# A change to a kernel

A Trainium2 kernel in raw Bass. Each change is traced through the code before it is run; then its result is given, and at the end why.

## The inputs

From the reference program:

~~~python
D_MODEL = 1024
BATCH = 1
SEQ = 256
DEPTH = 1
HEAD_DIM = 64
DIL_GROUPS = ((128, 1), (512, 4), (2048, 16))
DIL_HEADS_PER_GROUP = 4
DIL_HEADS = DIL_HEADS_PER_GROUP * len(DIL_GROUPS)
DIL_OUT = DIL_HEADS_PER_GROUP * HEAD_DIM
SB_HEADS = 8
SB_OUT = SB_HEADS * HEAD_DIM
ROPE_THETA = 500000.0
ROPE_DIMS = HEAD_DIM // 4
Q_BLOCK = 128
N_EXPERTS = 32
TOP_K = 4
D_EXPERT = D_MODEL
SWIGLU_ALPHA = 1.702
SWIGLU_LIMIT = 7.0
MOE_BLOCK = 256
NORM_EPS = 1e-6
NEG_INF = -1e30
IN_COLS = 3 * DIL_HEADS * HEAD_DIM + 3 * SB_HEADS * HEAD_DIM + 2 * D_MODEL
kernel_name = "hybrid_dilated_stickbreaking_moe_layer"
_drawn_inputs = setup_inputs
def setup_inputs(seed: int = 0) -> dict:
    key = jax.random.key(seed)
    ks = jax.random.split(key, 24)
    def normal(k, shape, scale):
        return jax.random.normal(k, shape, jnp.float32) * scale
    L, D, E, F = DEPTH, D_MODEL, N_EXPERTS, D_EXPERT
    positions = (jnp.arange(SEQ, dtype=jnp.int32)[None, :]
                 + jax.random.randint(ks[2], (BATCH, 1), 0, 4096, dtype=jnp.int32))
    return {
        "x": normal(ks[0], (BATCH, SEQ, D), 1.0),
        "c": normal(ks[1], (BATCH, D), 1.0),
        "positions": positions,
        "ada_w": normal(ks[3], (L, D, 6 * D), D ** -0.5),
        "ada_b": normal(ks[4], (L, 6 * D), 0.01),
        "norm_mix_pre": 1.0 + normal(ks[5], (L, D), 0.05),
        "norm_mix_post": 1.0 + normal(ks[6], (L, D), 0.05),
        "norm_ffn_pre": 1.0 + normal(ks[7], (L, D), 0.05),
        "norm_ffn_post": 1.0 + normal(ks[8], (L, D), 0.05),
        "w_in": normal(ks[9], (L, D, IN_COLS), D ** -0.5),
        "w_branch_a": normal(ks[10], (L, DIL_OUT, D), DIL_OUT ** -0.5),
        "w_branch_b": normal(ks[11], (L, SB_OUT, D), SB_OUT ** -0.5),
        "w_out": normal(ks[12], (L, D, D), D ** -0.5),
        "w_router": normal(ks[13], (L, D, E), D ** -0.5),
        "b_router": normal(ks[14], (L, E), 0.01),
        "w_up": normal(ks[15], (L, E, D, 2 * F), D ** -0.5),
        "b_up": normal(ks[16], (L, E, 2 * F), 0.01),
        "w_down": normal(ks[17], (L, E, F, D), F ** -0.5),
        "b_down": normal(ks[18], (L, E, D), 0.01),
    }
def setup_inputs(seed=0):
    import zlib
    import numpy as np
    out = dict(_drawn_inputs(seed))
    spreads = {}
    factors = {'b_up': 8.0, 'b_down': 8.0}
    for name, (base, spread) in spreads.items():
        noise = np.random.default_rng([zlib.crc32(name.encode()), seed]).standard_normal(out[name].shape)
        drawn = base * np.exp(spread * noise) if base else spread * noise
        out[name] = __import__('jax').numpy.asarray(drawn.astype(out[name].dtype))
    for name, factor in factors.items():
        out[name] = (out[name] * factor).astype(out[name].dtype)
    return out
~~~

## The kernel

This version passes the check below. Parts that the changes do not touch are left out, as marked.

~~~python
from contextlib import ExitStack
import numpy as np
import concourse.bass as bass
from concourse import mybir
ALU = mybir.AluOpType
ACT = mybir.ActivationFunctionType
F32 = mybir.dt.float32
I32 = mybir.dt.int32
AX_X = mybir.AxisListType.X
ds = bass.ds
P = 128
D = 1024
KT = D // P
T = 256
TT = T // P
HD = 64
NG, SLOTS = 3, 4
DIL_W = NG * SLOTS * HD
SB_H = 8
SB_W = SB_H * HD
QA, KA, VA = 0, DIL_W, 2 * DIL_W
QB = 3 * DIL_W
KB, VB = QB + SB_W, QB + 2 * SB_W
GA = QB + 3 * SB_W
GB = GA + D
HALF = 8
E = 32
TOPK = 4
F = 1024
FT = F // P
LIMIT, ALPHA = 7.0, 1.702
EPS = 1e-6
SCALE = HD ** -0.5
NEG = -1e30
CW = 512
RING = 6
PASSES = [[(4, 0)], [(2, 0)], [(2, 0), (4, 64)], [(1, 0)],
          [(1, 0), (4, 128)], [(1, 0), (2, 128)], [(1, 0), (1, 128)]]
CLASS_FROM = [33, 65, 97, 129, 161, 193]
NC = len(PASSES)
HALVES = [1, 1, 1, 1, 2, 2, 2]
TURN_BANKS = [[6], [4], [4, 5], [4, 6], [4, 5, 6], [4, 5, 6], [4, 5, 6, 7]]
GATHER_BANKS = [(5, 7), (6, 7), (7, 6), (5, 7), (4, 5), (4, 5), (4, 5)]
EXTRA_BANKS = (4, 5, 6, 4)
DOWN_BANKS = [[[4]], [[5]], [[4], [5]], [[4, 6]], [[4, 5], [6]], [[4, 5], [6]], [[4, 5], [6, 7]]]
MAX_U, MAX_T, MAX_D = 8, 4, 4
TRI = 384
def up_units(k):
    out = []
    for h in range(HALVES[k]):
        bank = 4
        for p, (G, _) in enumerate(PASSES[k]):
            each = 2 * F // HALVES[k] // G
            w = min(CW, each)
            for j in range(each // w):
                cols_ = [h * F + g * each + j * CW for g in range(G)]
                out.append((h, p, bank, w, cols_, h * each // 2 + j * CW // 2))
                bank += 1
    return out
def down_tiles(k, p):
    G = PASSES[k][p][0]
    parts = HALVES[k]
    each = KT // parts // G
    place = {}
    for h in range(parts):
        for g in range(G):
            for r in range(each):
                place[h * (KT // parts) + g * each + r] = (h * each + r, g)
    return [place[i] for i in range(FT)]
C_ID = 0
C_EPS = C_ID + P
C_SEL = C_EPS + 1
C_FREQ = C_SEL + 1
C_FIRST = C_FREQ + HALF
C_ONE, C_LE, C_GE, C_ST, C_NG, C_IOTA = (C_FIRST + i * P for i in range(6))
C_MASK = C_IOTA + T
C_I32 = C_MASK + NG * P + NG * T
C_I64 = C_I32 + P
C_STACK = C_I64 + P
C_W = C_STACK + E
R_ADAB, R_G = 0, 48
R_C = R_G + 4 * KT
R_N = R_C + KT
# ... lines 84 to 93 left out
    at = C_MASK
    for tt in range(TT):
# ... lines 96 to 108 left out
def two_pi_parts():
    a = np.float32(6.28125)
    b = np.float32(np.round((2 * np.pi - float(a)) * 2.0 ** 20) / 2.0 ** 20)
    return float(a), float(b), float(np.float32(2 * np.pi - float(a) - float(b)))
class Units:
    def __init__(self, full, free):
        self.full, self.free, self.count, self.place = full, free, [0] * 8, {}
    def add(self, name, bank):
        self.place[name] = (bank, self.count[bank])
        self.count[bank] += 1
    def bank(self, name):
        return self.place[name][0]
    def wait_free(self, eng, name):
        b, n = self.place[name]
        if not isinstance(n, int) or n > 0:
            eng.wait_ge(self.free[b], n)
    def wait_full(self, eng, name):
        b, n = self.place[name]
        eng.wait_ge(self.full[b], n + 1)
    def wait_read(self, eng, name):
        b, n = self.place[name]
        eng.wait_ge(self.free[b], n + 1)
def layer_kernel(nc, a, out):
    ctx = ExitStack()
    with ctx:
        def sb(name, width, dt=F32, rows=P):
            return ctx.enter_context(nc.sbuf_tensor(name, [rows, width], dt))
        def sem(name):
            return ctx.enter_context(nc.semaphore(name))
# ... lines 138 to 140 left out
        hT = sb("hT", KT * T)
# ... lines 142 to 144 left out
        grow = sb("grow", D)
        b_down_sb = sb("b_down_sb", D, rows=E)
# ... lines 147 to 151 left out
        small = sb("small", 96)
# ... lines 153 to 164 left out
        def slot(g):
            s = g % RING
            return ring[:, s * KT * CW:(s + 1) * KT * CW]
        def chunk(g, width=CW, kt=KT):
            return slot(g)[:, 0:kt * width].rearrange("p (k n) -> p k n", k=kt)
# ... lines 170 to 172 left out
        def region(at, shape):
            n = int(np.prod(shape))
            v = arena[:, at:at + n]
            if len(shape) == 2:
                v = v.rearrange("p (x y) -> p x y", x=shape[0])
            elif len(shape) == 3:
                v = v.rearrange("p (x y z) -> p x y z", x=shape[0], y=shape[1])
            return v
# ... lines 181 to 189 left out
        brw = region(2048, (4, T))
        h2 = region(8192, (TT, D))
        XT = region(2048, (KT, T))
        hid = region(4096, (2, F))
        hidT = region(6144, (2, F))
        Y = hid
        S = region(10240, (TT, T))
        Sg = region(10752, (2, TT * P))
        GT = region(11264, (2, T))
        GTg = {4: hT[:, 0:4 * T].rearrange("p (g t) -> p g t", g=4),
               2: hT[:, 4 * T:6 * T].rearrange("p (g t) -> p g t", g=2)}
        xw = region(11776, (8, T))
        pick = yaT[:, :].rearrange("p (c m) -> p c m", c=4)
        lg = region(13824, (8, TT * E))
        posm = region(14336, (TT, E + 1))
        gate = region(14336 + 2 * (E + 1), (TT, E + 1))
        top = region(14336 + 4 * (E + 1), (TT, 8))
        posm2 = region(14336 + 4 * (E + 1) + 16, (TT, E + 1))
        posm64 = region(0, (TT, E + 1))
        gT = region(14592, (T,))
        lpT = region(10240, (T,))
        row2 = region(4096, (D,))
        def junk(tt):
            return arena[:, 8192 + tt * D:8192 + (tt + 1) * D]
        diag1 = hT[:, 0:D]
        diag2 = region(2048, (D,))
        psum = ctx.enter_context(nc.psum_tensor("psum", [P, 8 * 512], F32))
        ps = [psum[:, b * 512:(b + 1) * 512] for b in range(8)]
        bank_full = [sem(f"bank_full{b}") for b in range(8)]
        bank_free = [sem(f"bank_free{b}") for b in range(8)]
        slot_full = [sem(f"slot_full{s}") for s in range(RING)]
        ld_cst, ld_rows, ld_x, ld_pos, ld_small = map(sem, (
            "ld_cst", "ld_rows", "ld_x", "ld_pos", "ld_small"))
        xn_ready, ec_ready, silu_ready, ang_ready, rope_ready = map(sem, (
            "xn_ready", "ec_ready", "silu_ready", "ang_ready", "rope_ready"))
        rot_done, pick_ready, sb_na, sb_e, sb_ln = map(sem, (
            "rot_done", "pick_ready", "sb_na", "sb_e", "sb_ln"))
        sb_sp, sb_l, sb_w, dl_max, dl_exp = map(sem, (
            "sb_sp", "sb_l", "sb_w", "dl_max", "dl_exp"))
        dl_p, sig_ready, merged_ready, diag_ready, x1_ready = map(sem, (
            "dl_p", "sig_ready", "merged_ready", "diag_ready", "x1_ready"))
        x1n_ready, sel_ready, lexp_ready, lmax_ready, gate_ready = map(sem, (
            "x1n_ready", "sel_ready", "lexp_ready", "lmax_ready", "gate_ready"))
        cls_ready, s_ready, g_ready, sg_ready = map(sem, (
            "cls_ready", "s_ready", "g_ready", "sg_ready"))
        m_ready, act_ready, acc_done, out_ready, stored = map(sem, (
            "m_ready", "act_ready", "acc_done", "out_ready", "stored"))
        rms_ready, sq_ready = map(sem, (
            "rms_ready", "sq_ready"))
        up_full, up_read, dn_full, dn_read, ht_full, ht_read, gt_full, gt_read, xg_full, xg_read = map(sem, (
            "up_full", "up_read", "dn_full", "dn_read", "ht_full", "ht_read", "gt_full", "gt_read",
            "xg_full", "xg_read"))
        up_tile = [sem(f"up_tile{i}") for i in range(KT)]
        dn_tile = [sem(f"dn_tile{i}") for i in range(FT // 2)]
        up_used, dn_used, gt_zero = sem("up_used"), sem("dn_used"), sem("gt_zero")
        xe_full, xe_read = sem("xe_full"), sem("xe_read")
        chain = sem("chain")
        front = []
        where = {}
        def add_chunk(name, src, kt=KT, width=CW):
            where[name] = len(front)
            front.append((src.rearrange("(k p) n -> p k n", p=P), kt, width))
        ada = a["ada_w"][0]
        w_in = a["w_in"][0]
        for m in range(4):
            add_chunk(f"ada{m}", ada[:, m * CW:(m + 1) * CW])
        for name, c0 in (("sbq", QB), ("sbk", KB), ("sbv", VB), ("qk0", 0), ("qk1", CW), ("qk2", 2 * CW), ("va0", VA)):
            add_chunk(name, w_in[:, c0:c0 + CW])
        add_chunk("va1", w_in[:, VA + CW:VA + DIL_W], KT, DIL_W - CW)
        for m in range(4):
# ... lines 260 to 268 left out
        NF = len(front)
        un = Units(bank_full, bank_free)
# ... lines 271 to 302 left out
        for dh in range(2):
# ... lines 304 to 328 left out
        def up_weights(kk):
            return slot(NF + kk // 2)[:, kk % 2 * 2 * F:(kk % 2 + 1) * 2 * F]
        def down_weights(kk):
            return slot(NF + 4 + kk // 4)[:, kk % 4 * D:(kk % 4 + 1) * D]
        def by_class(eng, cls, body, tag, root):
            only = [eng.engine]
            nc.br_cmp(cls, 0, f"{tag}_near", f"{tag}_rare1", "IS_EQ", engines=only)
            for k in range(1, NC):
                nc.switch_bb(f"{tag}_rare{k}", parent=root)
                if k < NC - 1:
                    nc.br_cmp(cls, k, f"{tag}_far{k}", f"{tag}_rare{k + 1}", "IS_EQ", engines=only)
                else:
                    nc.br(f"{tag}_far{k}", engines=only)
            with nc.body(f"{tag}_near", parent=root, valid_engines=only):
                body(0)
                nc.br(f"{tag}_done", engines=only)
            nc.switch_bb(f"{tag}_done", parent=root)
            def others():
                for k in range(1, NC):
                    with nc.body(f"{tag}_far{k}", parent=root, valid_engines=only):
                        body(k)
                        nc.br(f"{tag}_done", engines=only)
                    yield k
            return others()
# ... lines 353 to 369 left out
        def _(sp):
            rows = small_rows
            for r, name, count in ((R_C, "c", KT), (R_ADAB, "ada_b", 48), (R_G, "norm_mix_pre", KT),
                                   (R_G + KT, "norm_mix_post", KT), (R_G + 2 * KT, "norm_ffn_pre", KT),
                                   (R_G + 3 * KT, "norm_ffn_post", KT)):
                sp.dma_start(rows[r:r + count, :], a[name][0].rearrange("(k p) -> k p", p=P)).then_inc(ld_rows, 16)
            sp.dma_start(cst[:, 0:C_FIRST], a["cst"][:, 0:C_FIRST]).then_inc(ld_cst, 16)
            sp.dma_start(x3, a["x"][0].rearrange("(t p) d -> p t d", p=P)).then_inc(ld_x, 16)
            for g, (src, kt, width) in enumerate(front):
                if g >= RING:
                    sp.wait_ge(*released[names[g - RING]])
                sp.dma_start(chunk(g, width, kt), src).then_inc(slot_full[g % RING], 16)
            def up_load(e, kk):
                src = a["w_up"][0][ds(e, 1), kk * P:(kk + 1) * P, :]
                sp.dma_start(up_weights(kk), src.rearrange("e p n -> p (e n)")).then_inc(up_tile[kk], 16)
            def down_load(e, j):
                to = slot(NF + 4 + j // 2)[:, j % 2 * 2 * D:(j % 2 + 1) * 2 * D].rearrange("p (k n) -> p k n", k=2)
                src = a["w_down"][0][ds(e, 1), j * 2 * P:(j + 1) * 2 * P, :]
                sp.dma_start(to, src.rearrange("e (k p) n -> p (e k) n", p=P)).then_inc(dn_tile[j], 16)
            for kk in range(KT):
                if kk % 2 == 0:
                    sp.wait_ge(*released[names[NF + kk // 2 - RING]])
                up_load(0, kk)
            for j in range(FT // 2):
                if j % 2 == 0:
                    sp.wait_ge(*released[names[NF + 4 + j // 2 - RING]])
                down_load(0, j)
            with sp.Fori(1, E) as e:
                for kk in range(KT):
                    if kk < KT - 2:
                        sp.wait_ge(up_used, (KT - 2) * e - (KT - 2) + kk + 1)
                    elif kk == KT - 2:
                        sp.wait_ge(up_full, MAX_U * e)
                    up_load(e, kk)
                for j in range(FT // 2):
                    if j < FT // 2 - 1:
                        sp.wait_ge(dn_used, (FT // 2 - 1) * e - (FT // 2 - 1) + j + 1)
                    else:
                        sp.wait_ge(dn_full, MAX_D * e)
                    down_load(e, j)
            for tt in range(TT):
                sp.wait_ge(out_ready, 2 * (tt + 1))
                sp.dma_start(out[0, tt * P:(tt + 1) * P, :], xn3[:, tt, :]).then_inc(stored, 16)
            sp.wait_ge(stored, 16 * TT)
        @block.tensor
        def _(pe):
            def arrived(name):
                g = where[name]
                pe.wait_ge(slot_full[g % RING], 16 * (g // RING + 1))
                return g
            def fill(name, steps):
                un.wait_free(pe, name)
                for s in steps:
                    ins = pe.matmul(s[0], s[1], s[2], start=s[3], stop=s[4], skip_group_check=True)
                ins.then_inc(bank_full[un.bank(name)], 1)
            def turn(name, pairs):
                un.wait_free(pe, name)
                for o, i_, idn in pairs:
                    ins = pe.transpose(o, i_, idn)
                ins.then_inc(bank_full[un.bank(name)], 1)
            def bank(name):
                return ps[un.bank(name)]
            def tok_unit(name, w, tt, width=CW, col=0, last=True, first=True):
                o = bank(name)[:, col:col + width]
                return [(o, hT3[:, k, tt * P:(tt + 1) * P], w[:, k, 0:width], k == 0, k == KT - 1) for k in range(KT)]
            def chan_unit(name, w, m0):
                r = []
                for m in range(2):
                    c0 = (m0 + m) * P
                    r += [(bank(name)[:, m * T:(m + 1) * T], w[:, k, c0:c0 + P], hT3[:, k, :], k == 0, k == KT - 1)
                          for k in range(KT)]
                return r
            def ada_part(unit, ms, rows_sb):
                def rows(m):
                    name = f"ar{m}"
                    w = chunk(arrived(f"ada{m}"))
                    fill(name, [(bank(name)[32 * (k % 4):32 * (k % 4) + 32, :], silu_rep[:, k * 32:(k + 1) * 32],
                                 w[:, k, :], k < 4, k >= 4) for k in range(KT)])
                def columns(n, m):
                    un.wait_read(pe, f"ar{m}")
                    if n == 0:
                        un.wait_free(pe, unit)
                    for q in range(4):
                        ins = pe.matmul(bank(unit)[:, 4 * n + q:4 * n + q + 1],
                                        rows_sb[:, m % 2 * CW + q * P:m % 2 * CW + (q + 1) * P],
                                        cst[:, C_SEL:C_SEL + 1], start=True, stop=True, skip_group_check=True)
                    return ins
                pe.wait_ge(silu_ready, 1)
                for n, m in enumerate(ms):
                    rows(m)
                    if n:
                        columns(n - 1, ms[n - 1])
                columns(len(ms) - 1, ms[-1]).then_inc(bank_full[un.bank(unit)], 1)
            pe.wait_ge(ld_cst, 16)
            pe.wait_ge(ld_rows, 96)
# ... lines 465 to 472 left out
            for n in ("sbq", "sbk"):
                g = arrived(n)
                for m in range(2):
                    steps = chan_unit(f"{n}{m}", chunk(g), 2 * m)
                    if n == "sbq" and m == 0:
                        un.wait_free(pe, "sbq0")
                        for k in range(KT - 1):
                            if k % 2 == 0:
                                un.wait_read(pe, f"hT{k // 2}")
                            pe.matmul(steps[k][0], steps[k][1], steps[k][2], start=k == 0, stop=False,
                                      skip_group_check=True)
# ... lines 484 to 489 left out
            def sb_head(h):
                r = slice(h % 2 * HD, h % 2 * HD + HD)
                return sbT[r, h // 2, :], sbT[r, 4 + h // 2, :]
            def sb_scores(h):
                if h == 0:
                    for n in ("sbv0", "sbv1"):
                        un.wait_read(pe, n)
                q, k = sb_head(h)
                z = bank(f"z{h}")
                fill(f"z{h}", [(z[:, 0:T], k[:, 0:P], q, True, True),
                               (z[:, T:TRI], k[:, P:T], q[:, P:T], True, True)])
            def sb_sums(h):
                pe.wait_ge(sb_sp, h + 1)
                sp_ = sbw[:, 6 + h % 2, :]
                c = bank(f"c{h}")
                fill(f"c{h}", [(c[:, 0:T], tri_ge, sp_[:, 0:T], True, False),
                               (c[:, P:T], ones, sp_[:, T:TRI], False, True),
                               (c[:, T:TRI], tri_ge, sp_[:, T:TRI], True, True)])
            def sb_out(h):
                pe.wait_ge(sb_w, h + 1)
                w = sbw[:, 4 + h % 2, :]
                v = [vtok[:, tt, DIL_W + h * HD:DIL_W + (h + 1) * HD] for tt in range(TT)]
                name = f"sbo{h // 2}"
                if h % 2 == 0:
                    un.wait_free(pe, name)
                o = bank(name)[h % 2 * HD:h % 2 * HD + HD, :]
                pe.matmul(o[:, 0:T], v[0], w[:, 0:T], start=True, stop=False, skip_group_check=True)
                ins = pe.matmul(o[:, P:T], v[1], w[:, T:TRI], start=False, stop=True, skip_group_check=True)
                if h % 2:
                    ins.then_inc(bank_full[un.bank(name)], 1)
# ... lines 520 to 541 left out
            def gate_unit(n):
                cname = f"gate{n // 2}"
                g = arrived(cname)
                fill(f"g{n}", chan_unit(f"g{n}", chunk(g), 2 * (n % 2)))
            def dil_head(i, g):
                h = g * SLOTS + i
                r = slice(h % 2 * HD, h % 2 * HD + HD)
                return qkT[r, h // 2, :], qkT[r, 6 + h // 2, :]
# ... lines 550 to 586 left out
            for m in range(KT):
                b = bank(f"br{m}")
                fill(f"br{m}", [(b[:, 0:T], wa[:, k, m * P:(m + 1) * P],
                                        yaT[:, k * T:(k + 1) * T], k == 0, k == 1) for k in range(2)] +
                            [(b[:, T:2 * T], wb[:, k, m * P:(m + 1) * P],
                              ybT[:, k * T:(k + 1) * T], k == 0, k == 3) for k in range(4)])
            def y_unit(tt, dh):
                w = chunk(arrived(f"wo{dh}"))
                n = f"y{tt}{dh}"
                fill(n, [(bank(n)[:, :], merged[:, k, tt * P:(tt + 1) * P], w[:, k, :], k == 0, k == KT - 1)
                         for k in range(KT)])
# ... lines 598 to 600 left out
            ada_part("ada_b", range(4, 10), grow)
            def spread(unit, n, dg, half):
                pe.wait_ge(diag_ready, n)
                fill(unit, [(bank(unit)[:, :], ones, dg[:, half * 512:(half + 1) * 512], True, True)])
# ... lines 605 to 622 left out
            def turn_back(tt):
                for hf in range(2):
                    n = f"hb{tt}{hf}"
                    turn(n, [(bank(n)[:, k * P:(k + 1) * P], hT3[:, 4 * hf + k, tt * P:(tt + 1) * P], ident)
                             for k in range(4)])
            turn_back(0)
            un.wait_read(pe, "lpart")
            fill("logit", [s for tt in range(TT) for s in
                           [(ps[3][:, tt * E:(tt + 1) * E], lpT[:, tt * P:(tt + 1) * P], cst[:, C_STACK:C_STACK + E],
                             True, False),
                            (ps[3][:, tt * E:(tt + 1) * E], cst[0:1, C_ONE:C_ONE + P], b_router_sb[0:1, :],
                             False, True)]])
            turn_back(1)
            pe.wait_ge(sel_ready, 1)
            sel = lg[:, 2, :]
            fill("rank", [(ps[1][:, 0:E], tri_le, sel[:, 0:E], True, True),
                          (ps[1][:, E:2 * E], ones, sel[:, 0:E], True, False),
                          (ps[1][:, E:2 * E], tri_le, sel[:, E:2 * E], False, True),
                          (ps[1][:, 2 * E:3 * E], ones, sel[:, 0:E], True, False),
                          (ps[1][:, 2 * E:3 * E], ones, sel[:, E:2 * E], False, True)])
            spread("grow2a", 2, diag2, 0)
            spread("grow2b", 2, diag2, 1)
            pe.wait_ge(gate_ready, 1)
            turn("gateT", [(ps[2][0:E, tt * P:(tt + 1) * P], gate[:, tt, 0:E], ident) for tt in range(TT)])
            un.wait_read(pe, "gateT")
            for b in range(4):
                tt, dh = b // 2, b % 2
                un.wait_free(pe, f"acc{b}")
                pe.matmul(ps[b][:, :], gT[0:E, tt * P:(tt + 1) * P], b_down_sb[:, dh * 512:(dh + 1) * 512],
                          start=True, stop=True, skip_group_check=True)
            for n in ("hb00", "hb01", "hb10", "hb11"):
                un.wait_read(pe, n)
            un.wait_read(pe, "grow2a")
            un.wait_read(pe, "grow2b")
            pe.wait_ge(cls_ready, 1)
            def gather(b, q, first, end):
                for i in range(2):
                    for tt in range(TT):
                        ins = pe.matmul(ps[b][:, i * T:i * T + end - first], h2[:, tt, (2 * q + i) * P:(2 * q + i + 1) * P],
                                        S[:, tt, first:end], start=(tt == 0), stop=(tt == 1), skip_group_check=True)
                return ins
            def gathers(banks, i):
                for kk in range(4 * i, 4 * i + 4):
                    for tt in range(TT):
                        ins = pe.matmul(ps[banks[i]][:, kk % 4 * P:(kk % 4 + 1) * P],
                                        h2[:, tt, kk * P:(kk + 1) * P], S[:, tt, 0:P],
                                        start=(tt == 0), stop=(tt == 1), skip_group_check=True)
                ins.then_inc(xg_full, 1)
            pe.wait_ge(s_ready, 1)
            gathers(GATHER_BANKS[-1], 0)
            gathers(GATHER_BANKS[-1], 1)
            def body(e, k):
                passes, units = PASSES[k], up_units(k)
                n_u, n_t, n_d = len(units), len(TURN_BANKS[k]), sum(map(len, DOWN_BANKS[k]))
                two = HALVES[k] == 2
# ... lines 678 to 697 left out
                def up_bias(u):
                    _, p, b, w, firsts, _ = units[u]
                    G, _ = passes[p]
                    if b == 7:
                        pe.wait_ge(gt_read, e + 1)
                    for g, c0 in enumerate(firsts):
                        pe.matmul(ps[b][g * P // G:(g + 1) * P // G, 0:w], pick[:, c0 // CW, 0:P // G],
                                  bup[:, c0 % CW:c0 % CW + w], start=True, stop=False, skip_group_check=True)
                def up_step(u, kk):
                    _, p, b, w, firsts, _ = units[u]
                    G, t0 = passes[p]
                    wt = up_weights(kk)
                    for g, c0 in enumerate(firsts):
                        ins = pe.matmul(ps[b][g * P // G:(g + 1) * P // G, 0:w], XT[:, kk, t0:t0 + P // G],
                                        wt[:, c0:c0 + w], start=False, stop=kk == KT - 1, skip_group_check=True)
                    return ins
                for h in range(HALVES[k]):
                    mine = [u for u in range(n_u) if units[u][0] == h]
                    release = h == HALVES[k] - 1
                    for u in mine:
                        if h:
                            pe.wait_ge(up_read, acts + u - len(mine) + 1)
                        up_bias(u)
                    last = KT if len(mine) == 1 else KT - 2
                    for kk in range(last):
# ... lines 723 to 728 left out
                        elif release and kk < KT - 2:
                            ins.then_inc(up_used, 1)
                    if last < KT:
                        if h == 0:
# ... lines 733 to 738 left out
                def turn_four(i):
                    at = 0
                    for p, (G, _) in enumerate(passes):
                        blocks = KT // G
                        for c in range(-(-blocks // 4)):
                            if at == i:
                                b = ps[TURN_BANKS[k][i]]
                                lo, hi = 4 * c, min(4 * c + 4, blocks)
                                u = max(u for u in range(n_u) if units[u][1] == p and units[u][5] < hi * P)
                                pe.wait_ge(act_ready, acts + (n_u if two else u + 1))
                                for q in range(lo, hi):
                                    ins = pe.transpose(b[:, (q - lo) * P:(q - lo + 1) * P],
# ... lines 751 to 753 left out
                if not two:
                    pe.wait_ge(s_ready, e + 2)
                    pe.wait_ge(gt_read, e + 1)
                if k == 0 or k == 1:
                    gathers(GATHER_BANKS[k], 0)
# ... lines 759 to 765 left out
                elif k == 3:
# ... lines 767 to 769 left out
                    gathers(GATHER_BANKS[k], 1)
                else:
                    for i in range(n_t):
                        turn_four(i)
                pe.wait_ge(ht_read, MAX_T * e + MAX_T)
                for kk in range(FT):
                    if kk % 2 == 0:
                        pe.wait_ge(dn_tile[kk // 2], 16 * e + 16)
                    for p, (G, _) in enumerate(passes):
                        M, W = P // G, D // G
                        q, of = down_tiles(k, p)[kk]
                        for d, b in enumerate(DOWN_BANKS[k][p]):
                            w = min(W, CW)
                            for g in range(G):
                                ins = pe.matmul(ps[b][g * M:(g + 1) * M, 0:w],
                                                hidT[:, p, q * P + of * M:q * P + (of + 1) * M],
                                                down_weights(kk)[:, g * W + d * CW:g * W + d * CW + w],
                                                start=kk == 0, stop=kk == FT - 1, skip_group_check=True)
                            if kk == FT - 1:
                                ins.then_inc(dn_full, 1)
                    if kk % 2 and kk < FT - 1:
                        ins.then_inc(dn_used, 1)
                pe.wait_ge(dn_read, MAX_D * e + MAX_D)
                for p, (G, _) in enumerate(passes):
                    W = D // G
                    for g in range(G):
                        for tt in range(TT):
                            gates_ = (GT[:, p, :] if G == 1 else GTg[G][:, g, :])[:, tt * P:(tt + 1) * P]
                            for c0 in range(g * W, (g + 1) * W, min(W, CW)):
                                w = min(W, CW)
                                ins = pe.matmul(ps[2 * tt + c0 // CW][:, c0 % CW:c0 % CW + w], gates_,
                                                Y[:, p, c0 - g * W:c0 - g * W + w],
                                                start=False, stop=True, skip_group_check=True)
                ins.then_inc(acc_done, 1)
                if two:
                    pe.wait_ge(s_ready, e + 2)
                    gathers(GATHER_BANKS[k], 0)
                    gathers(GATHER_BANKS[k], 1)
            experts(pe, "pe", lambda e, root: [by_class(pe, pe.value_load(cls_i[0:1, ds(e, 1)]), lambda k: body(e, k), "pe", root)])
        @block.scalar
        def _(act):
            for tt in range(TT):
# ... lines 812 to 814 left out
            n_sq = [0]
            def root_mean_square(src, tt, dst, junk):
                n_sq[0] += 1
                act.activation(junk, src, ACT.Square, accum_out=small[:, dst + tt:dst + tt + 1]).then_inc(sq_ready, 1)
                act.wait_ge(sq_ready, n_sq[0])
                act.activation(small[:, dst + tt:dst + tt + 1], small[:, dst + tt:dst + tt + 1], ACT.Sqrt,
                               scale=1.0 / D, bias=cst[:, C_EPS:C_EPS + 1]).then_inc(rms_ready, 1)
            act.wait_ge(ld_cst, 16)
            for tt in range(TT):
                root_mean_square(x3[:, tt, :], tt, 18, qk[:, tt, 0:D])
            un.wait_read(act, "rows")
            act.activation(small[:, 8:16], cols[:, R_C:R_C + KT], ACT.Exp, scale=-1.0).then_inc(ec_ready, 1)
            act.wait_ge(ang_ready, 1)
            act.activation(rope[:, 4 * 16:6 * 16], rope[:, 2 * 16:4 * 16], ACT.Sin).then_inc(rope_ready, 1)
            def copy_out(name, dst, src=None):
                un.wait_full(act, name)
                b = ps[un.bank(name)]
                ins = act.activation(dst, b[:, :] if src is None else src, ACT.Copy)
                ins.then_inc(bank_free[un.bank(name)], 1)
            def two(ap):
                return ap.rearrange("p a b -> p (a b)")
            def ada_rows(ms, to):
                for m in ms:
                    copy_out(f"ar{m}", to[:, m % 2 * CW:(m % 2 + 1) * CW])
# ... lines 839 to 843 left out
            act.dma_start(b_router_sb[:, :], a["b_router"]).then_inc(ld_small, 16)
            act.dma_start(b_down_sb[:, :], a["b_down"][0]).then_inc(ld_small, 16)
            for m in range(2):
                copy_out(f"sbq{m}", two(sbT[:, 2 * m:2 * m + 2, :]))
# ... lines 848 to 851 left out
            def sb_exp(h):
                act.wait_ge(sb_na, h + 1)
                act.activation(sbw[:, 2 + h % 2, :], sbw[:, h % 2, :], ACT.Exp).then_inc(sb_e, 1)
                act.wait_ge(sb_e, h + 1)
                act.activation(sbw[:, h % 2, :], sbw[:, 2 + h % 2, :], ACT.Ln, bias=1.0).then_inc(sb_ln, 1)
            def sb_weights(h):
                act.wait_ge(sb_l, h + 1)
                act.activation(sbw[:, 4 + h % 2, :], sbw[:, 8 + h % 2, :], ACT.Exp).then_inc(sb_w, 1)
            def sb_copy(p):
                copy_out(f"sbo{p}", ybT[:, p * T:(p + 1) * T], ps[un.bank(f"sbo{p}")][:, 0:T])
# ... lines 862 to 878 left out
            def gate_copy(n):
                copy_out(f"g{n}", two(gates[:, 2 * n:2 * n + 2, :]))
# ... lines 881 to 900 left out
            for tt in range(TT):
                for dh in range(2):
                    un.wait_full(act, f"y{tt}{dh}")
                root_mean_square(psum[:, 2 * tt * 512:(2 * tt + 2) * 512], tt, 38, junk(tt))
                if tt == 1:
# ... lines 906 to 917 left out
            act.wait_ge(x1_ready, 4)
            copy_out("grow2a", grow[:, 0:512])
            copy_out("grow2b", grow[:, 512:D])
            copy_out("gateT", gT[0:E, :], ps[un.bank("gateT")][0:E, 0:T])
            def extra_out(q, n):
                return act.activation(XT[:, 2 * q:2 * q + 2, P:n],
                                      ps[EXTRA_BANKS[q]][:, :].rearrange("p (i t) -> p i t", i=2)[:, :, 0:n - P],
                                      ACT.Copy)
            def tokens_out(banks, i):
                act.activation(XT[:, 4 * i:4 * i + 4, 0:P], ps[banks[i]][:, :].rearrange("p (k t) -> p k t", k=4),
                               ACT.Copy).then_inc(xg_read, 1)
            act.wait_ge(cls_ready, 1)
            for i in range(2):
                act.wait_ge(xg_full, i + 1)
                tokens_out(GATHER_BANKS[-1], i)
            act.wait_ge(gt_zero, 1)
            def body(e, k):
                passes, units = PASSES[k], up_units(k)
                n_u = len(units)
                two = HALVES[k] == 2
                n = passes[-1][1] + P // passes[-1][0]
                act.wait_ge(gt_full, e + 1)
                act.sem_inc(sg_ready, MAX_U - n_u) if n_u < MAX_U else None
                if not two:
                    act.sem_inc(xe_read, 4)
                for p, (G, _) in enumerate(passes):
                    for g in range(G):
                        r = slice(g * P // G, (g + 1) * P // G)
                        ins = act.activation(GT[:, p, :] if G == 1 else GTg[G][r, g, :],
                                             ps[7][r, p * T:(p + 1) * T], ACT.Copy)
                ins.then_inc(gt_read, 1)
                if two:
                    for q in range(4):
                        act.wait_ge(xe_full, 4 * e + q + 1)
                        extra_out(q, n).then_inc(xe_read, 1)
                for u, (_, _, _, w, _, _) in enumerate(units):
                    act.wait_ge(g_ready, MAX_U * e + MAX_U - n_u + u + 1)
                    act.activation(xw[:, 4 + u % 2, 0:w // 2], xw[:, u % 2, 0:w // 2], ACT.Sigmoid,
                                   scale=ALPHA).then_inc(sg_ready, 1)
                for i in range(2):
                    act.wait_ge(xg_full, 2 * e + i + 3)
                    tokens_out(GATHER_BANKS[k], i)
            experts(act, "act",
                    lambda e, root: [by_class(act, act.value_load(cls_i[0:1, ds(e, 1)]), lambda k: body(e, k), "act", root)])
            act.wait_ge(acc_done, E)
            for tt in range(TT):
                root_mean_square(psum[:, 2 * tt * 512:(2 * tt + 2) * 512], tt, 46, junk(tt))
        @block.vector
        def _(v):
            n_chain = [0]
            def link(ins):
                n_chain[0] += 1
                ins.then_inc(chain, 1)
                v.wait_ge(chain, n_chain[0])
            def rstd(dst, n):
                v.wait_ge(rms_ready, 2 * n)
                link(v.reciprocal(dst, dst))
# ... lines 975 to 1012 left out
            def mod_part(unit, m0, m1):
                un.wait_full(v, unit)
                ins = v.tensor_tensor(mod[:, m0:m1], ps[un.bank(unit)][:, 0:m1 - m0], cols[:, m0:m1], ALU.add)
                ins.then_inc(bank_free[un.bank(unit)], 1)
                un.wait_read(v, unit)
            def scale_cols(dst, m0, gain):
                link(v.scalar_tensor_tensor(out=small[:, dst:dst + KT], in0=mod[:, m0:m0 + KT], scalar=1.0,
                                            in1=cols[:, R_G + gain * KT:R_G + (gain + 1) * KT],
                                            op0=ALU.add, op1=ALU.mult))
            mod_part("ada_a", 0, 16)
            scale_cols(64, 8, 0)
            for q in range(4):
                un.wait_full(v, f"hT{q}")
                for i in range(2):
                    k = 2 * q + i
# ... lines 1028 to 1030 left out
            def blocks(ap):
                return ap[:, 0:P], ap[:, T:TRI]
            def sb_first(h):
                un.wait_full(v, f"z{h}")
                z = ps[un.bank(f"z{h}")][:, 0:TRI]
                if h >= 2:
                    v.wait_ge(sb_w, h - 1)
                zs = sbw[:, 8 + h % 2, :]
                v.tensor_scalar(zs, z, SCALE, None, ALU.mult).then_inc(bank_free[un.bank(f"z{h}")], 1)
                un.wait_read(v, f"z{h}")
                v.scalar_tensor_tensor(out=sbw[:, h % 2, :], in0=zs, scalar=-1.0, in1=zs, op0=ALU.mult,
                                       op1=ALU.min).then_inc(sb_na, 1)
                link(v.tensor_scalar(sbw[:, 6 + h % 2, :], zs, 0.0, None, ALU.max))
            def sb_second(h):
                v.wait_ge(sb_ln, h + 1)
                s = sbw[:, 6 + h % 2, :]
                link(v.tensor_tensor(s, s, sbw[:, h % 2, :], ALU.add))
                for d_ in blocks(s):
                    ins = v.tensor_tensor(d_, d_, cst[:, C_ST:C_ST + P], ALU.mult)
                link(ins)
                v.sem_inc(sb_sp, 1)
            def sb_third(h):
                un.wait_full(v, f"c{h}")
                L = sbw[:, 8 + h % 2, :]
                ins = v.tensor_tensor(L, L, ps[un.bank(f"c{h}")][:, 0:TRI], ALU.subtract)
                ins.then_inc(bank_free[un.bank(f"c{h}")], 1)
                un.wait_read(v, f"c{h}")
                for d_ in blocks(L):
                    ins = v.tensor_tensor(d_, d_, cst[:, C_NG:C_NG + P], ALU.add)
                link(ins)
                v.sem_inc(sb_l, 1)
# ... lines 1062 to 1129 left out
            def diagonals(dst, m0, gain, wait=None):
                link(v.tensor_tensor(small[:, 80:88], mod[:, m0:m0 + KT],
                                     cols[:, R_G + gain * KT:R_G + (gain + 1) * KT], ALU.mult))
                for k in range(KT):
                    ins = v.tensor_scalar(dst[:, k * P:(k + 1) * P], ident, small[:, 80 + k:81 + k], None, ALU.mult)
                link(ins)
                v.sem_inc(diag_ready, 1)
# ... lines 1137 to 1142 left out
            for tt in range(TT):
                v.wait_ge(rms_ready, 3 + 2 * tt)
                link(v.reciprocal(small[:, 38 + tt:39 + tt], small[:, 38 + tt:39 + tt]))
                for dh in range(2):
                    n_ = f"y{tt}{dh}"
                    w = xn3[:, tt, dh * 512:(dh + 1) * 512]
                    ins = v.scalar_tensor_tensor(out=w, in0=ps[un.bank(n_)][:, :], scalar=small[:, 38 + tt:39 + tt],
                                                 in1=grow[:, dh * 512:(dh + 1) * 512], op0=ALU.mult, op1=ALU.mult)
                    ins.then_inc(bank_free[un.bank(n_)], 1)
                    un.wait_read(v, n_)
                    r = x3[:, tt, dh * 512:(dh + 1) * 512]
                    link(v.tensor_tensor(r, r, w, ALU.add))
# ... lines 1155 to 1213 left out
            def one_hot(e, k):
                for tt in range(TT):
                    v.tensor_scalar(S[:, tt, :], iota, posm[:, tt, ds(e, 1)], None, ALU.is_equal)
                for p, (G, t0) in enumerate(PASSES[k]):
                    slots = cst[:, {1: C_IOTA, 2: C_I64, 4: C_I32}[G]:][:, 0:P]
                    for tt in range(TT):
                        ins = v.tensor_scalar(Sg[:, p, tt * P:(tt + 1) * P], slots,
                                              {0: posm, 64: posm64, P: posm2}[t0][:, tt, ds(e, 1)],
                                              gate[:, tt, ds(e, 1)], ALU.is_equal, ALU.mult)
                ins.then_inc(s_ready, 1)
            v.wait_ge(cls_ready, 1)
            first = v.value_load(cls_i[0:1, 0:1])
            for k in range(NC):
                with v.If(first == k):
                    one_hot(0, k)
            un.wait_full(v, "hb11")
            v.memset(hT[:, 0:6 * T], 0.0).then_inc(gt_zero, 1)
            v.wait_ge(ld_small, 64)
            def body(e, k):
                passes, units = PASSES[k], up_units(k)
                n_u, n_t, n_d = len(units), len(TURN_BANKS[k]), sum(map(len, DOWN_BANKS[k]))
                base = MAX_U * e + MAX_U - n_u
                for count, missing in ((up_read, MAX_U - n_u), (g_ready, MAX_U - n_u), (m_ready, MAX_U - n_u),
                                       (act_ready, MAX_U - n_u), (ht_read, MAX_T - n_t), (dn_read, MAX_D - n_d)):
                    if missing:
                        v.sem_inc(count, missing)
                def clamped(u):
                    _, _, b, w, _, _ = units[u]
                    if u >= 2:
                        v.wait_ge(act_ready, base + u - 1)
                    v.wait_ge(up_full, base + u + 1)
                    two_ = ps[b][:, 0:w].rearrange("p (n two) -> p two n", two=2)
                    v.tensor_scalar(xw[:, u % 2, 0:w // 2], two_[:, 0, :], LIMIT, None, ALU.min).then_inc(g_ready, 1)
                    v.tensor_scalar(xw[:, 2 + u % 2, 0:w // 2], two_[:, 1, :], LIMIT, -LIMIT, ALU.min,
                                    ALU.max).then_inc(up_read, 1)
                def finish(u):
                    _, p, _, w, _, to = units[u]
                    h = w // 2
                    v.wait_ge(sg_ready, base + u + 1)
                    v.tensor_tensor(xw[:, 6 + u % 2, 0:h], xw[:, u % 2, 0:h], xw[:, 4 + u % 2, 0:h],
                                    ALU.mult).then_inc(m_ready, 1)
                    v.wait_ge(m_ready, base + u + 1)
                    v.scalar_tensor_tensor(out=hid[:, p, to:to + h], in0=xw[:, 2 + u % 2, 0:h], scalar=1.0,
                                           in1=xw[:, 6 + u % 2, 0:h], op0=ALU.add, op1=ALU.mult).then_inc(act_ready, 1)
                for u in range(n_u + 1):
                    if u < n_u:
                        clamped(u)
                    if u >= 1:
                        finish(u - 1)
                at = 0
                for p, (G, _) in enumerate(passes):
                    for lo in range(0, KT // G, 4):
                        hi = min(lo + 4, KT // G)
                        v.wait_ge(ht_full, MAX_T * e + MAX_T - n_t + at + 1)
                        v.tensor_copy(hidT[:, p, lo * P:hi * P],
                                      ps[TURN_BANKS[k][at]][:, 0:(hi - lo) * P]).then_inc(ht_read, 1)
                        at += 1
                at = 0
                for p, (G, _) in enumerate(passes):
                    w = min(D // G, CW)
                    for d, b in enumerate(DOWN_BANKS[k][p]):
                        v.wait_ge(dn_full, MAX_D * e + MAX_D - n_d + at + 1)
                        v.tensor_copy(Y[:, p, d * w:(d + 1) * w], ps[b][:, 0:w]).then_inc(dn_read, 1)
                        at += 1
            def expert(e, root):
                cls = v.value_load(cls_i[0:1, ds(e, 1)])
                v.wait_ge(xg_full, 2 * e + 1)
                v.tensor_copy(pick, ident[:, ds(e * 4, 4)].rearrange("p (c m) -> p c m", m=1).broadcast_to(
                    [P, 4, P])).then_inc(pick_ready, 1)
                v.wait_ge(xg_full, 2 * e + 2)
                v.wait_ge(gt_full, e + 1)
                v.wait_ge(xe_full, 4 * e + 4)
                following = v.value_load(cls_i[0:1, ds(e + 1, 1)])
                return [by_class(v, following, lambda k: one_hot(e + 1, k), "hot", root),
                        by_class(v, cls, lambda k: body(e, k), "dve", root)]
            experts(v, "dve", expert)
            rstd(small[:, 46:48], 4)
            un.wait_read(v, "grow2a")
            un.wait_read(v, "grow2b")
            for tt in range(TT):
                for dh in range(2):
                    w = xn3[:, tt, dh * 512:(dh + 1) * 512]
                    link(v.scalar_tensor_tensor(out=w, in0=ps[2 * tt + dh][:, :], scalar=small[:, 46 + tt:47 + tt],
                                                in1=grow[:, dh * 512:(dh + 1) * 512], op0=ALU.mult, op1=ALU.mult))
                    v.tensor_tensor(w, w, x3[:, tt, dh * 512:(dh + 1) * 512], ALU.add).then_inc(out_ready, 1)
_OUT = (1, T, D)
def kernel(**inputs):
    import concourse.bacc as _bacc
    from concourse.bass_utils import run_bass_kernel_spmd as _run
    nc = _bacc.Bacc("TRN2", target_bir_lowering=False, num_devices=1)
    arrays, a = {}, {}
    for name, value in list(inputs.items()) + [("cst", constants())]:
        v = np.ascontiguousarray(value)
        arrays[f"in_{name}"] = v
        a[name] = nc.dram_tensor(f"in_{name}", v.shape, mybir.dt.from_np(v.dtype), kind="ExternalInput").ap()
    out = nc.dram_tensor("out_0", _OUT, F32, kind="ExternalOutput").ap()
    layer_kernel(nc, a, out)
    r = _run(nc, [arrays], core_ids=[0])
    return r.results[0]["out_0"]
~~~

## The check

Each version is built for the chip and then run in the instruction-level simulator with its race detector on. The run must end, and the outputs must be finite and agree with the reference within bounds. A version can fail by a data race, a semaphore race, a deadlock, NaN or inf, wrong values, a read of memory that it has not written, or a refusal by the build. The simulator fills memory that was never written with NaN and refuses most reads of bytes that still belong to an earlier tile.

## Change 1, to the kernel above

~~~diff
--- before.py
+++ after.py
@@ -196,8 +196,6 @@
         S = region(10240, (TT, T))
         Sg = region(10752, (2, TT * P))
         GT = region(11264, (2, T))
-        GTg = {4: hT[:, 0:4 * T].rearrange("p (g t) -> p g t", g=4),
-               2: hT[:, 4 * T:6 * T].rearrange("p (g t) -> p g t", g=2)}
         xw = region(11776, (8, T))
         pick = yaT[:, :].rearrange("p (c m) -> p c m", c=4)
         lg = region(13824, (8, TT * E))
@@ -241,7 +239,7 @@
             "xg_full", "xg_read"))
         up_tile = [sem(f"up_tile{i}") for i in range(KT)]
         dn_tile = [sem(f"dn_tile{i}") for i in range(FT // 2)]
-        up_used, dn_used, gt_zero = sem("up_used"), sem("dn_used"), sem("gt_zero")
+        up_used, dn_used = sem("up_used"), sem("dn_used")
         xe_full, xe_read = sem("xe_full"), sem("xe_read")
         chain = sem("chain")
         front = []
@@ -791,15 +789,16 @@
                         ins.then_inc(dn_used, 1)
                 pe.wait_ge(dn_read, MAX_D * e + MAX_D)
                 for p, (G, _) in enumerate(passes):
-                    W = D // G
-                    for g in range(G):
-                        for tt in range(TT):
-                            gates_ = (GT[:, p, :] if G == 1 else GTg[G][:, g, :])[:, tt * P:(tt + 1) * P]
-                            for c0 in range(g * W, (g + 1) * W, min(W, CW)):
-                                w = min(W, CW)
-                                ins = pe.matmul(ps[2 * tt + c0 // CW][:, c0 % CW:c0 % CW + w], gates_,
-                                                Y[:, p, c0 - g * W:c0 - g * W + w],
-                                                start=False, stop=True, skip_group_check=True)
+                    W, w = D // G, min(D // G, CW)
+                    for half in range(TT):
+                        for n_ in range(max(G, 2)):
+                            g = n_ // 2 + G // 2 * (n_ % 2) if G > 1 else 0
+                            tt = (n_ // 2 + half) % TT if G == 4 else half
+                            c0 = g * W + (n_ * CW if G == 1 else 0)
+                            r = slice(g * P // G, (g + 1) * P // G)
+                            ins = pe.matmul(ps[2 * tt + c0 // CW][:, c0 % CW:c0 % CW + w],
+                                            GT[r, p, tt * P:(tt + 1) * P], Y[r, p, c0 - g * W:c0 - g * W + w],
+                                            start=False, stop=True, skip_group_check=True)
                 ins.then_inc(acc_done, 1)
                 if two:
                     pe.wait_ge(s_ready, e + 2)
@@ -930,7 +929,6 @@
             for i in range(2):
                 act.wait_ge(xg_full, i + 1)
                 tokens_out(GATHER_BANKS[-1], i)
-            act.wait_ge(gt_zero, 1)
             def body(e, k):
                 passes, units = PASSES[k], up_units(k)
                 n_u = len(units)
@@ -940,12 +938,8 @@
                 act.sem_inc(sg_ready, MAX_U - n_u) if n_u < MAX_U else None
                 if not two:
                     act.sem_inc(xe_read, 4)
-                for p, (G, _) in enumerate(passes):
-                    for g in range(G):
-                        r = slice(g * P // G, (g + 1) * P // G)
-                        ins = act.activation(GT[:, p, :] if G == 1 else GTg[G][r, g, :],
-                                             ps[7][r, p * T:(p + 1) * T], ACT.Copy)
-                ins.then_inc(gt_read, 1)
+                act.activation(GT[:, 0:len(passes), :],
+                               ps[7][:, 0:len(passes) * T].rearrange("p (c t) -> p c t", t=T), ACT.Copy).then_inc(gt_read, 1)
                 if two:
                     for q in range(4):
                         act.wait_ge(xe_full, 4 * e + q + 1)
@@ -1226,8 +1220,6 @@
             for k in range(NC):
                 with v.If(first == k):
                     one_hot(0, k)
-            un.wait_full(v, "hb11")
-            v.memset(hT[:, 0:6 * T], 0.0).then_inc(gt_zero, 1)
             v.wait_ge(ld_small, 64)
             def body(e, k):
                 passes, units = PASSES[k], up_units(k)
~~~

### Trace

1. The diff, hunk by hunk.
   - Hunk 1 deletes `GTg`, the views of `hT` for G = 4 and G = 2.
   - Hunk 2 deletes semaphore `gt_zero`.
   - Hunk 3 rewrites the PE combine into banks 0 to 3: operands become `GT[r, p, ...]` and `Y[r, p, ...]`, with a new order of g and tt.
   - Hunk 4 deletes `act.wait_ge(gt_zero, 1)`.
   - Hunk 5 replaces the Scalar copies from bank 7 with one copy into `GT[:, 0:len(passes), :]`, which increments `gt_read`.
   - Hunk 6 deletes Vector's wait on `hb11` and its memset of `hT`.

2. Hunks 1 and 2, the names. The printed uses of `GTg` were the PE combine and the Scalar copy, both rewritten. The printed uses of `gt_zero` were its declaration, the Scalar wait and the memset's increment, all removed. Body and experts are partly left out, and no hidden use is assumed.

3. Hunk 3, coverage. Does the new loop visit each (g, tt, column) exactly once?
   - G = 4: W = 256 and w = 256. For n_ = 0, 1, 2, 3, g = 0, 2, 1, 3. At half 0, tt = 0, 0, 1, 1; at half 1, tt = 1, 1, 0, 0. All eight pairs occur once. c0 = g·256 gives 0, 512, 256, 768.
   - G = 2: W = 512. n_ = 0, 1 gives g = 0, 1 and tt = half, which is four pairs with c0 = 0, 512.
   - G = 1: `max(G, 2)` gives two trips, g = 0 and c0 = 0, 512. W = 1024, w = 512, tt = half. The Y columns are 0:512 and 512:1024.
   
   For G = 4 and 2 the Y columns are 0:w, since c0 - g·W = 0. Old and new loops produce the same set of products.

4. Hunk 3, the values. The old gates for group g held bank 7's rows r and zeros in the other rows, because the memset zeroed them and only `GTg[G][r, g, :]` was written. The sum over 128 rows therefore reduced to rows r of Y. The new contraction takes only those rows, `slice(g * P // G, (g + 1) * P // G)`. For G = 4 and g = 3 that is rows 96:128; for G = 2 and g = 1 it is rows 64:128. For G = 1, r is 0:128. The results agree up to adding zeros.

5. Hunk 3, legality. The stationary operand is 32, 64 or 128 rows by 128 columns; the moving operand has the same rows and 256 or 512 columns. Both begin at the same partition, one of 0, 32, 64, 96. The TensorE page of the Trainium skill lets row tiles sit at 0/32/64/96 with position following the operands' start. The output spans 128 partitions from 0. The widest output is 512 fp32, and 256 + 256 = 512 for g = 1 or 3, so each stays in one bank.

6. Hunk 3, accumulation bits. Banks 0 to 3 were opened by the `b_down_sb` matmuls with `start=True` across 512 columns and 128 output partitions. Every combine matmul has `start=False`. The bits are set on every column, so each one adds; changing the contraction rows does not change the output partitions.

7. Hunk 3, row tiles and banks. The PSUM page warns that different row tiles may not write one bank at once. Do neighbouring matmuls collide? For G = 4 the (g, bank) sequence is (0,0), (2,1), (1,2), (3,3), then (0,2), (2,3), (1,0), (3,1).
   - Each run of four uses four distinct banks.
   - The fifth needs row group 0, which the first occupied, and lands in bank 2, which the third (row group 1) wrote. The third began a few nanoseconds after the first, so the tail of its stream could brush the start of the fifth on silicon. Its columns are 256:512 and the fifth's are 0:256, so no address is shared.
   - G = 2 gives (0,0), (1,1), (0,2), (1,3): each bank is touched once.
   
   Program order is the only thing between the third and fifth. The TensorE page says matmuls start and end in program order, which covers addresses but not bank timing between row tiles. This stays open as a narrow hardware exposure; whether the check models row-tile overlap on one engine is not shown.

8. Step 7 across passes. Class 2 is [(2, 0), (4, 64)]. Pass 0 ends with bank 2 (rows 0:64) and bank 3 (rows 64:128). Pass 1 opens with bank 0 rows 0:32, bank 1 rows 64:96, bank 2 rows 32:64, bank 3 rows 96:128. The bank 2 and bank 3 writers share row groups with the previous writers of those banks, so they cannot run beside them. Class 6, two G = 1 passes, uses the whole array each time.

9. Hunk 5, shapes and bytes. `GT` is region(11264, (2, T)), ending at 11776 where `xw` begins. The class has at most two passes, so at most 512 columns are written. The source `ps[7][:, 0:len(passes) * T]` becomes [128, c, 256], matching the destination. The old code read all 128 rows of the same columns for each pass, since the slices r over g cover 0:128; the new read touches no new PSUM byte. PSUM to SBUF in fp32 is legal for ScalarE. With one pass the second half of `GT` stays unwritten, and the combine reads only p = 0.

10. Hunk 5, overwriting `GT`. Could Scalar overwrite expert e's gates while PE still combines? Scalar waits `gt_full` ≥ e + 1 for expert e: 1 at e = 0, 17 at e = 16, 32 at e = 31. The increments are in the left-out part of body, which fills bank 7 in PE order after the previous expert's combine. PE completes matmuls in order, so reaching the count implies the earlier combine has ended. In the other direction, PE waits `gt_read` ≥ e + 1 before combine when `not two`, and a unit in bank 7 waits it in `up_bias`; for the two-half classes, four half-width units of 512 per pass reach bank 7. For class 4, G = 1 has two units (4, 5) and G = 4 has one (6) per half, so bank 7 is not reached.

11. Class 4 corrected for ordering: does its combine wait for `gt_read`? Scalar increments `gt_read` before its `extra_out` copies and its sigmoids. PE waits `dn_read`, which Vector raises after `ht_full`, itself after `act_ready`, after `sg_ready` from Scalar's later sigmoids. Scalar is strict FIFO, so the `GT` copy ended before those sigmoids. The chain closes at `v.wait_ge(sg_ready, base + u + 1)`. Class 5 follows the same chain, and in class 6 it holds as well.

12. Hunks 4 and 6, lost ordering. Did `gt_zero` protect anything else? Scalar's first `GT` write still follows `gt_full` ≥ 1, and PE's gathers follow `pe.wait_ge(s_ready, 1)`, raised by the last `one_hot(0, k)` instruction. Vector's only removed work after that is the memset. The `hb11` wait guarded `hT` against PE's transposes reading it; with nobody writing `hT` now, that hazard is gone. PE itself keeps `un.wait_read(pe, n)` for all four hb units, so their banks are released before reuse.

13. Ending counts. `ins` after the new loop is always the last matmul, so `acc_done` rises once per expert to E = 32, and Scalar's final `wait_ge(acc_done, E)` is met. `gt_read` rises once per body. No waiter on a deleted increment remains in the printed lines.

14. Weighing. Values, shapes, counts and buffer reuse all close. The riskiest new access is the G = 4 row-tiled accumulation into banks 0 to 3, with bank 2 passing from row group 1 to row group 0 two matmuls apart; in-order matmuls and disjoint columns settle the data, leaving only a possible bank conflict. The forecast is a pass, with a bank conflict as the runner-up.

Verdict before the run: it passes the check (chance of passing: 82 in 100).

### Result

The version failed with a data race.

~~~text
PsumBankConflict: PSUM bank conflict (core 0): PE WRITE(psum) and the earlier PE WRITE(psum) both use PSUM bank 2, partitions 0-31, and nothing orders them: the earlier instruction is PE instruction #921 and engine PE is only synchronized with PE instructions through #914. PSUM collision: two Tensor Engine matmuls from different row tiles (stationary operands at SBUF partitions 32 and 0, tiling mode 32x128) write the same PSUM bank quadrant (partitions 0-127 and 0-127) without ordering. The PE array runs different row tiles of one tiling mode concurrently; on trn2 this is NRT error 1004 (PSUM_COLLISION) at 4 or more fp32 columns per matmul and silently wrong sums at 1-2 columns.
Prior Instruction I-1724 :  PE Matmult out=[dt.float32@psum_set+1280:[[4096, 128], [1, 256]]] in=[dt.float32@area_set+547840:[[16896, 32], [1, 256]], dt.float32@area_set+554368:[[16896, 32], [1, 128]]] start_tensor_calc=False stop_tensor_calc=True tile_size=(32, 128) tile_position=(32, 0) 
Current Instruction I-1726 :  PE Matmult out=[dt.float32@psum_set+1024:[[4096, 128], [1, 256]]] in=[dt.float32@area_set+7168:[[16896, 32], [1, 256]], dt.float32@area_set+13696:[[16896, 32], [1, 128]]] start_tensor_calc=False stop_tensor_calc=True tile_size=(32, 128) tile_position=(0, 0) 
~~~

## Trying a fix

Step 7 found it: #921 (I-1724, row tile 32) is its third matmul and I-1726 (row tile 0) its fifth, both in bank 2, with PE synchronized only through #914. Every G = 4 bank takes two row groups, so a completion wait between the halves is needed.

~~~diff
--- before.py
+++ after.py
@@ -240,5 +240,5 @@
         up_tile = [sem(f"up_tile{i}") for i in range(KT)]
         dn_tile = [sem(f"dn_tile{i}") for i in range(FT // 2)]
-        up_used, dn_used = sem("up_used"), sem("dn_used")
+        up_used, dn_used, half_done = sem("up_used"), sem("dn_used"), sem("half_done")
         xe_full, xe_read = sem("xe_full"), sem("xe_read")
         chain = sem("chain")
@@ -800,4 +800,8 @@
                                             GT[r, p, tt * P:(tt + 1) * P], Y[r, p, c0 - g * W:c0 - g * W + w],
                                             start=False, stop=True, skip_group_check=True)
+                        if half == 0 and p == len(passes) - 1:
+                            ins.then_inc(half_done, 1)
+                            if G == 4:
+                                pe.wait_ge(half_done, e + 1)
                 ins.then_inc(acc_done, 1)
                 if two:
~~~

The first half's last matmul raises `half_done`, and in-order completion covers the other three before the second half starts. G = 4 is always the last pass, and every class increments once, so `e + 1` holds and cannot deadlock. One semaphore replaces the deleted `gt_zero`. The remaining risks are the change from G = 2 to G = 4 in class 2, where writers of one bank share rows, and a race hidden behind the conflict. A pass is likely. Chance of passing: 85 in 100.

The patched version passed the check.

The pass confirms that the wait removes the reported conflict and leaves no other that the check finds; the patched version was not run on a chip. It cures the fault and keeps the row tiles and the single `GT` copy. It gives up overlap between the halves for G = 4: the fifth matmul also waits for the fourth, which uses another bank. No run tested the change from pass 0 to pass 1 alone.

## Why change 1 failed

The PSUM page of the Trainium skill gives the rule: different row tiles of one tiling mode may not write one bank and quadrant at once, and software must order them. Disjoint columns do not help.

In the kernel before change 1, `GTg[G][:, g, :]` was 128 rows padded with zeros, so every combine matmul used the whole array.

A chip is at risk too: the page measured error 1004 at four or more columns. The overlap of this exact sequence was not run there.

The trace in hindsight. Step 7 found the exact handover and then left it as "a narrow hardware exposure", open on whether the check models row-tile overlap. Step 14 let "in-order matmuls and disjoint columns settle the data". The TensorE page of the Trainium skill says that different row tiles run concurrently, so starting and ending in order separates nothing. The printed list (1,2), (3,3), (0,2) with no wait was enough to decide.

Step 7 also missed its twin: (3,3) then (2,3) in bank 3, likewise two matmuls apart. The wait between the halves in the patched version covers both.

Step 10 is wrong in saying that "four half-width units of 512 per pass reach bank 7". In the two-half classes `up_units` gives two such units per G = 1 pass and half, so of these classes only class 6, with two such passes, reaches bank 7. Step 11's chain still covers classes 4 and 5.

To carry over. When a change narrows a matmul's contraction to row slices, list (row tile, PSUM bank and quadrants) for successive matmuls. Different row tiles of one tiling mode that write one bank and quadrant need something that orders them, such as a completion wait, or separate banks, whatever their columns.
